# A change to a kernel

A Trainium2 kernel in Tile. Each change is traced through the code before it is run; then its result is given, and at the end why.

## The inputs

From the reference program:

~~~python
D_MODEL = 2048
BATCH = 1
SEQ = 256
DEPTH = 2
CHUNK = 64
N_META = 16
N_MIXERS = 2
N_MLA = (DEPTH + N_MIXERS - 1) // N_MIXERS
N_LRU = DEPTH // N_MIXERS
MLA_HEADS = 16
Q_LORA = 512
KV_LORA = 512
QK_NOPE = 128
QK_ROPE = 64
V_HEAD = 128
ROPE_THETA = 10000.0
Q_BLOCK = 128
D_RNN = D_MODEL
RNN_BLOCKS = 16
RNN_BW = D_RNN // RNN_BLOCKS
CONV_W = 4
LRU_C = 8.0
D_FF = -(-8 * D_MODEL // (3 * 256)) * 256
RMS_EPS = 1e-6
NEG_BIG = -1e30
kernel_name = 'hybrid_mla_rglru_streaming_trunk'
~~~

The reference program's inputs, by name, type and shape:

~~~text
x: float32 [1, 256, 2048]
meta_tokens: float32 [16, 2048]
norm_mix: float32 [2, 2048]
norm_ffn: float32 [2, 2048]
norm_final: float32 [2048]
mla_w_in: float32 [1, 2048, 1088]
mla_q_norm: float32 [1, 512]
mla_kv_norm: float32 [1, 512]
mla_w_uq: float32 [1, 512, 3072]
mla_w_ukv: float32 [1, 512, 4096]
mla_w_o: float32 [1, 2048, 2048]
lru_w_in: float32 [1, 2048, 4096]
lru_conv_w: float32 [1, 4, 2048]
lru_conv_b: float32 [1, 2048]
lru_w_gate_a: float32 [1, 16, 128, 128]
lru_b_gate_a: float32 [1, 16, 128]
lru_w_gate_x: float32 [1, 16, 128, 128]
lru_b_gate_x: float32 [1, 16, 128]
lru_lambda: float32 [1, 2048]
lru_w_o: float32 [1, 2048, 2048]
ffn_w_gu: float32 [2, 2048, 11264]
ffn_w_down: float32 [2, 5632, 2048]
~~~

## The kernel

This version passes the check below.

~~~python
from contextlib import ExitStack
import numpy as np
import concourse.bass as bass
import concourse.tile as tile
from concourse import mybir
from concourse._compat import with_exitstack
F32 = mybir.dt.float32
F32R = mybir.dt.float32r
AF = mybir.ActivationFunctionType
ALU = mybir.AluOpType
P = 128
D = 2048
KD = D // P
SEQ = 256
META = 16
T = SEQ + META
CHUNK = 64
HEADS = 16
LORA = 512
KL = LORA // P
NOPE = 128
ROPE = 64
VH = 128
DFF = 5632
NF = DFF // P
CONV_W = 4
EPS = 1e-6
NEG = -1e30
SCALE = (NOPE + ROPE) ** -0.5
LRU_C = 8.0
FGROUPS = [(0, 16), (16, 32), (32, 44)]
LRU_GROUP = 4
QA, QB, QC = 0, META, META + 2 * CHUNK
VEC = {}
_n = 0
for _name, _w in [("gm0", KD), ("gf0", KD), ("gm1", KD), ("gf1", KD), ("gfin", KD),
                  ("qn", KL), ("kvn", KL), ("cw", CONV_W * KD), ("cb", KD),
                  ("ba", KD), ("bx", KD), ("lam", KD)]:
    VEC[_name] = _n
    _n += _w
NVEC = _n
CST = {}
_n = 0
for _name, _w in [("id", P), ("km", 2)]:
    CST[_name] = (_n, _n + _w)
    _n += _w
NCST = _n
RAW_BUFS = 6
W_BUFS = 6
@with_exitstack
def trunk(ctx: ExitStack, tc: tile.TileContext, a: dict):
    nc = tc.nc
    ctx.enter_context(tc.manual_schedule())
    cpool = ctx.enter_context(tc.tile_pool(name="cpool", bufs=1))
    xpool = ctx.enter_context(tc.tile_pool(name="xpool", bufs=1))
    wpool = ctx.enter_context(tc.tile_pool(name="wpool", bufs=3))
    tmp = ctx.enter_context(tc.tile_pool(name="tmp", bufs=2))
    ps_acc = ctx.enter_context(tc.tile_pool(name="ps_acc", bufs=4, space=bass.MemoryType.PSUM))
    vec = cpool.tile([P, NVEC], F32, name="vec")
    cst = cpool.tile([P, NCST], F32, name="cst")
    ones = cpool.tile([P, P], F32, name="ones")
    nc.gpsimd.memset(ones, 1.0)
    def v(name, i=0, n=1):
        c = VEC[name] + i
        return vec[:, c:c + n]
    def c(name):
        lo, hi = CST[name]
        return cst[:, lo:hi]
    ident = c("id")
    specs = []
    def add(ap, idx, cuts=None):
        base = len(specs)
        for i in idx:
            n = ap.shape[2]
            cc = cuts or (0, n // 2, n)
            for lo, hi in zip(cc, cc[1:]):
                specs.append((ap[i][:, lo:hi], hi - lo))
        return base
    b_win = add(a["w_in"], range(2 * KL + 1))
    b_att = len(specs)
    for j in range(HEADS // 2):
        add(a["w_att"], [j], [P * KL * x for x in (0, 2, 4, 5, 7)])
    b_wo = add(a["w_o"], range(KD))
    def add_ffn(l):
        gb, db = [], []
        for g, (f0, f1) in enumerate(FGROUPS):
            gb.append(add(a["w_gu"], range((l * NF + f0) * 2, (l * NF + f1) * 2)))
            db.append(add(a[f"w_dn{g}"], range(l * KD, (l + 1) * KD)))
        return gb, db
    ffn0 = add_ffn(0)
    b_xb, b_yb = {}, {}
    for n0 in range(0, KD, LRU_GROUP):
        for e, d in enumerate((b_xb, b_yb)):
            for n in range(n0, n0 + LRU_GROUP):
                d[n] = add(a["w_lin"], [2 * n + e])
    b_lo = add(a["w_lo"], range(KD))
    ffn1 = add_ffn(1)
    RAW, W, GATE = {}, {}, {}
    def tt(name, tag=None, bufs=None, n=T, dt=F32, pool=None):
        return (pool or tmp).tile([P, n], dt, tag=tag or name, name=name, bufs=bufs)
    def split(src, xh, xl):
        nc.scalar.copy(xh, src)
        nc.vector.tensor_tensor(xl, src, xh.bitcast(F32), op=ALU.subtract)
    def split_x(src, g, x, lo=0):
        xh, xl = x[0], x[1]
        nc.scalar.activation(xh[:, lo:], src[:, lo:], AF.Copy, scale=g)
        nc.vector.scalar_tensor_tensor(xl[:, lo:], src[:, lo:], g, xh[:, lo:].bitcast(F32),
                                       op0=ALU.mult, op1=ALU.subtract)
    def load(i):
        if i < len(specs):
            ap, n = specs[i]
            RAW[i] = wpool.tile([P, n], F32, tag="raw", name=f"raw{i}", bufs=RAW_BUFS)
            nc.sync.dma_start(out=RAW[i], in_=ap)
    def split_hi(i):
        if i < len(specs):
            W[i] = [wpool.tile([P, specs[i][1]], F32R, tag="wh", name=f"wh{i}", bufs=W_BUFS), None]
            nc.scalar.copy(W[i][0], RAW[i])
    def split_lo(i):
        if i < len(specs):
            wl = W[i][1] = wpool.tile([P, specs[i][1]], F32R, tag="wl", name=f"wl{i}", bufs=W_BUFS)
            nc.vector.tensor_tensor(wl, RAW.pop(i), W[i][0].bitcast(F32), op=ALU.subtract)
    def done(i):
        W.pop(i)
        split_hi(i + W_BUFS)
        split_lo(i + W_BUFS - 1)
        load(i + W_BUFS - 1 + RAW_BUFS)
    def mm3(ps, w, off, xs, ks, first, last, t0=0, both=False):
        wh, wl = w
        for j, k in enumerate(ks):
            x = xs[k]
            lo = (off + j) * P
            if both:
                nc.tensor.matmul(ps, lhsT=wh[:, lo:lo + P], rhs=x.both[:, :, t0:T], start=(k == first), stop=False)
                nc.tensor.matmul(ps[:, :T - t0], lhsT=wl[:, lo:lo + P], rhs=x[0][:, t0:T], start=False,
                                 stop=(k == last))
                continue
            xh, xl = x[0][:, t0:T], x[1][:, t0:T]
            nc.tensor.matmul(ps, lhsT=wh[:, lo:lo + P], rhs=xh, start=(k == first), stop=False)
            nc.tensor.matmul(ps, lhsT=wh[:, lo:lo + P], rhs=xl, start=False, stop=False)
            nc.tensor.matmul(ps, lhsT=wl[:, lo:lo + P], rhs=xh, start=False, stop=(k == last))
    def product(ps, i, xs, nk, t0=0, both=False, between=None):
        out = ps if both else ps[:, :T - t0]
        mm3(out, W[i], 0, xs, range(nk // 2), 0, nk - 1, t0, both)
        done(i)
        if between is not None:
            between()
        mm3(out, W[i + 1], 0, xs, range(nk // 2, nk), 0, nk - 1, t0, both)
    def acc_tile(name):
        return ps_acc.tile([P, 512], F32, tag="acc", name=name)
    class SumSq:
        def __init__(self, name, lo=0):
            self.name, self.lo = name, lo
            self.parts = {}
            self.n = 0
        def add(self, src, e=0):
            lo = self.lo
            square = nc.scalar.square
            if e == 2:
                square = lambda o, i: nc.gpsimd.tensor_tensor(o, i, i, op=ALU.mult)
            if e not in self.parts:
                acc = tt(f"ss{e}_{self.name}", tag="ssacc", bufs=2)
                self.parts[e] = acc[:, lo:]
                square(self.parts[e], src[:, lo:])
            else:
                sq = tt("sq", bufs=2)
                square(sq[:, lo:], src[:, lo:])
                eng = nc.vector if e == 1 else nc.gpsimd
                eng.tensor_tensor(self.parts[e], self.parts[e], sq[:, lo:], op=ALU.add)
            self.n += 1
        def newton(self, var, y, q):
            nc.vector.reciprocal(q, var)
            nc.scalar.activation(y, q, AF.Sqrt)
            nc.vector.tensor_tensor(q, y, y, op=ALU.mult)
            nc.vector.tensor_tensor(q, q, var, op=ALU.mult)
            nc.vector.tensor_scalar(q, q, -0.5, 1.5, op0=ALU.mult, op1=ALU.add)
        def variance(self, out, ps):
            nc.vector.tensor_scalar(out, ps, 1.0 / (self.n * P), EPS, op0=ALU.mult, op1=ALU.add)
        def rstd(self, out, pool, tag):
            lo = self.lo
            ps = pool.tile([P, 512], F32, tag=tag, name=f"ssps_{self.name}")
            accs = list(self.parts.values())
            for i, acc in enumerate(accs):
                nc.tensor.matmul(ps[:, lo:T], lhsT=ones, rhs=acc, start=(i == 0), stop=(i == len(accs) - 1))
            var, y, q = (tt(t, bufs=1)[:, lo:] for t in ("var", "rsy", "rsq"))
            self.variance(var, ps[:, lo:T])
            self.newton(var, y, q)
            nc.vector.tensor_tensor(out[:, lo:], y, q, op=ALU.mult)
        def rstd_soon(self, out, pool, tag):
            lo = self.lo
            NQ = -(-(T - lo) // P)
            NQ += (T - lo) % NQ != 0
            n = (T - lo) // NQ
            ps = pool.tile([P, 512], F32, tag=tag, name=f"ssps_{self.name}")
            accs = list(self.parts.values())
            for j in range(NQ):
                for i, acc in enumerate(accs):
                    nc.tensor.matmul(ps[:n, T + j:T + j + 1], lhsT=acc[:, j * n:(j + 1) * n], rhs=ones[:, 0:1],
                                     start=(i == 0), stop=(i == len(accs) - 1))
            var, y, q = (tt(t, n=4, bufs=1)[:n, :NQ] for t in ("vars", "rsys", "rsqs"))
            self.variance(var, ps[:n, T:T + NQ])
            self.newton(var, y, q)
            nc.vector.tensor_tensor(y, y, q, op=ALU.mult)
            diag = tt("diag", bufs=1)[:n, :NQ * n].rearrange("p (j t) -> p j t", j=NQ)
            nc.vector.tensor_tensor(diag, ident[:n, None, :n].broadcast_to([n, NQ, n]),
                                    y[:, :, None].broadcast_to([n, NQ, n]), op=ALU.mult)
            def end():
                nc.tensor.matmul(ps[:, lo:T], lhsT=ones[:n], rhs=diag, start=True, stop=True)
                nc.scalar.copy(out[:, lo:], ps[:, lo:T])
                return ps[:, lo:T]
            return end
    class Pair:
        def __init__(self, pool, name, tag=None, bufs=None):
            self.both = pool.tile([P, 2, T], F32R, name=name, tag=tag or name, bufs=bufs)
        def __getitem__(self, i):
            return self.both[:, i, :]
    def total(ps):
        low = tt("low", n=SEQ, bufs=2)
        nc.scalar.copy(low, ps[:, SEQ:2 * SEQ])
        return low, ps[:, :SEQ]
    hall = xpool.tile([P, KD, T], F32, name="hall")
    h = [hall[:, k, :] for k in range(KD)]
    X = [Pair(xpool, f"x{k}") for k in range(KD)]
    Y = [Pair(xpool, f"y{k}") for k in range(2 * KL)]
    rstd = xpool.tile([P, T], F32, name="rstd")
    half = KD // 2
    M0 = 3
    for i in range(2 * M0):
        RAW[i] = wpool.tile([P, half * P], F32, tag="raw", name=f"raw{i}", bufs=RAW_BUFS)
        W[i] = [wpool.tile([P, half * P], F32R, tag=t, name=f"{t}{i}", bufs=W_BUFS) for t in ("wh", "wl")]
    nc.sync.dma_start(out=vec, in_=a["vec"])
    parts = [(0, 1), (1, 3), (3, 5), (5, 8), (8, 12), (12, 16)]
    for k0, k1 in parts:
        i, b = divmod(k0, half)
        sl = slice(b * P, (b + k1 - k0) * P)
        nc.sync.dma_start(out=hall[:, k0:k1, :], in_=a["hT"][:, k0:k1, :])
        for j in range(i, 2 * M0, 2):
            nc.sync.dma_start(out=RAW[j][:, sl], in_=specs[j][0][:, sl])
    for i in range(2 * M0, RAW_BUFS):
        load(i)
    nc.sync.dma_start(out=cst, in_=a["cst"])
    warm = acc_tile("warm")
    for i in range(8):
        nc.tensor.matmul(warm[:, :P], lhsT=ones, rhs=ones, start=True, stop=True)
    ss = SumSq("n0")
    LATE = (3, 6, 9, 11, 13, 15)
    first = [acc_tile(f"win{m}") for m in range(M0)]
    for k0, k1 in parts:
        i, b = divmod(k0, half)
        sl = slice(b * P, (b + k1 - k0) * P)
        split(RAW[i][:, sl], W[i][0][:, sl], W[i][1][:, sl])
        for k in range(k0, k1):
            split_x(h[k], v("gm0", k), X[k])
            if k not in LATE:
                ss.add(h[k], 2)
        for j in range(i + 2, 2 * M0, 2):
            split(RAW[j][:, sl], W[j][0][:, sl], W[j][1][:, sl])
        for m in range(M0):
            mm3(first[m][:, :T], W[i + 2 * m], b, X, range(k0, k1), 0, KD - 1)
    for i in range(W_BUFS):
        RAW.pop(i)
        load(i + RAW_BUFS)
    def refill(i):
        W.pop(i)
        split_hi(i + W_BUFS)
        if i:
            split_lo(i + W_BUFS - 1)
            load(i + W_BUFS - 1 + RAW_BUFS)
    refill(0)
    refill(1)
    for k in LATE:
        ss.add(h[k], 1)
    nc.vector.tensor_tensor(ss.parts[2], ss.parts[2], ss.parts.pop(1), op=ALU.add)
    refill(2)
    att = ctx.enter_context(ExitStack())
    apool = att.enter_context(tc.tile_pool(name="apool", bufs=1))
    ps_s = att.enter_context(tc.tile_pool(name="ps_s", bufs=2, space=bass.MemoryType.PSUM))
    CQ, CK = Y[:KL], Y[KL:]
    cst2 = apool.tile([P, 2, T], F32, name="cst2")
    nc.sync.dma_start(out=cst2, in_=a["rope"])
    rstd_q = apool.tile([P, T], F32, name="rstd_q")
    rstd_k = apool.tile([P, T], F32, name="rstd_k")
    cosq = apool.tile([P, T], F32, name="cosq")
    sinq = apool.tile([P, T], F32, name="sinq")
    kr = [apool.tile([P, T], F32, name=f"kr{i}") for i in range(2)]
    NST = 3
    mxs = [apool.tile([P, 3], F32, name=f"mxs{i}") for i in range(NST)]
    sms = [apool.tile([P, 3], F32, name=f"sms{i}") for i in range(NST)]
    for t in mxs + sms:
        nc.gpsimd.memset(t, 1.0)
    def rope(ps, cs, sn, out):
        sw = tt("sw", bufs=2, pool=apool)
        nc.scalar.copy(sw[0:64], ps[64:128, :T])
        nc.scalar.copy(sw[64:128], ps[0:64, :T])
        nc.vector.tensor_tensor(out, ps[:, :T], cs, op=ALU.mult)
        nc.gpsimd.tensor_tensor(sw, sw, sn, op=ALU.mult)
        nc.gpsimd.tensor_tensor(out, out, sw, op=ALU.add)
    krs = []
    ssc = {"q": SumSq("cq"), "k": SumSq("ck")}
    def win_out(m, ps):
        cc = tt(f"cc{m}", tag="cc", bufs=4, pool=apool)
        nc.vector.tensor_tensor(cc, ps[:, :T], rstd, op=ALU.mult)
        return cc
    def win_split(m, cc):
        which = "q" if m < KL else "k"
        split_x(cc, v("qn" if which == "q" else "kvn", m % KL), Y[m])
        ssc[which].add(cc)
    def win_rope(ps):
        cosk, sink = tt("cosk", bufs=1, pool=apool), tt("sink", bufs=1, pool=apool)
        nc.gpsimd.tensor_tensor(cosk, cst2[:, 0, :], rstd, op=ALU.mult)
        nc.gpsimd.tensor_tensor(sink, cst2[:, 1, :], rstd, op=ALU.mult)
        krf = tt("krf", bufs=1, pool=apool)
        rope(ps, cosk, sink, krf)
        krs.append(krf)
    first.append(acc_tile(f"win{M0}"))
    b = b_win + 2 * M0
    mm3(first[M0][:, :T], W[b], 0, X, range(half), 0, KD - 1)
    end = ss.rstd_soon(rstd, ps_s, "s")
    refill(3)
    mm3(first[M0][:, :T], W[b + 1], 0, X, range(half, KD - 2), 0, KD - 1)
    end()
    mm3(first[M0][:, :T], W[b + 1], half - 2, X, range(KD - 2, KD), 0, KD - 1)
    ccs = [win_out(m, ps) for m, ps in enumerate(first)]
    for m, cc in enumerate(ccs):
        win_split(m, cc)
        if m < 2:
            refill(4 + m)
    done(b)
    done(b + 1)
    for m in range(M0 + 1, 2 * KL + 1):
        ps = acc_tile(f"win{m}")
        b = b_win + 2 * m
        product(ps, b, X, KD)
        if m == 2 * KL:
            end = ssc["k"].rstd_soon(rstd_k, ps_s, "s")
            win_rope(ps)
        else:
            win_split(m, win_out(m, ps))
        done(b + 1)
        if m == KL + 1:
            ssc["q"].rstd(rstd_q, ps_s, "s")
            nc.gpsimd.tensor_tensor(cosq, cst2[:, 0, :], rstd_q, op=ALU.mult)
            nc.gpsimd.tensor_tensor(sinq, cst2[:, 1, :], rstd_q, op=ALU.mult)
    qT, qrT, kT, vT, probs = {}, {}, {}, {}, {}
    def project(hd, w, off, xs, rs, tag, bufs):
        ps = acc_tile(f"{tag}{hd}")
        mm3(ps[:, :T], w, off, xs, range(KL), 0, KL - 1)
        if tag == "qr":
            out = tt(f"qr{hd}", tag=tag, bufs=bufs, pool=apool)
            rope(ps, cosq, sinq, out)
            return out
        out = tt(f"{tag}{hd}", tag=tag, bufs=bufs, pool=apool)
        nc.vector.tensor_tensor(out, ps[:, :T], rs, op=ALU.mult)
        return out
    TILES = [(QA, QB), (QB, QC), (QC, T)]
    def scores(hd):
        j, e = divmod(hd, 2)
        ps = ps_s.tile([P, 512], F32, tag="s", name=f"s{hd}")
        out = []
        off = 0
        for q0, q1 in TILES[::-1]:
            rows, nk = q1 - q0, q1
            sc = ps[:rows, off:off + nk]
            off += nk
            nc.tensor.matmul(sc, lhsT=qT[hd][:, q0:q1], rhs=kT[hd][:, :nk], start=True, stop=False)
            nc.tensor.matmul(sc, lhsT=qrT[j][:, q0:q1], rhs=kr[e][:, :nk], start=False, stop=True)
            out.append(sc)
        return out[::-1]
    def softmax_in(hd, sc):
        mx, sm = mxs[hd % NST], sms[hd % NST]
        pr = []
        for i in (2, 1, 0):
            rows, nk = sc[i].shape
            if i:
                blk = sc[i][:CHUNK, nk - CHUNK:nk]
                nc.vector.tensor_scalar(blk, blk, NEG, None, op0=ALU.add)
            nc.vector.reduce_max(mx[:rows, i:i + 1], sc[i], axis=mybir.AxisListType.X)
        nc.vector.tensor_scalar(mx, mx, -SCALE, None, op0=ALU.mult)
        for i in (2, 1, 0):
            rows, nk = sc[i].shape
            p = apool.tile([P, nk], F32, tag=f"p{i}", name=f"p{i}_{hd}", bufs=2)
            nc.scalar.activation(p[:rows], sc[i], AF.Exp, bias=mx[:rows, i:i + 1], scale=SCALE,
                                 accum_out=sm[:rows, i:i + 1])
            pr.append(p)
        probs[hd] = pr[::-1]
    def softmax_out(hd):
        sm = sms[hd % NST]
        nc.vector.reciprocal(sm, sm)
        for i, (q0, q1) in enumerate(TILES):
            rows = q1 - q0
            p = probs[hd][i]
            nc.vector.tensor_scalar(p[:rows], p[:rows], sm[:rows, i:i + 1], None, op0=ALU.mult)
    def transposes(hd):
        pa, pb, pc = probs.pop(hd)
        vv = vT.pop(hd)
        t1 = ps_s.tile([P, 512], F32, tag="t1", name=f"t1_{hd}", bufs=1)
        t2 = ps_s.tile([P, 512], F32, tag="t2", name=f"t2_{hd}", bufs=1)
        def tr(out, in_):
            n = in_.shape[0]
            nc.tensor.transpose(out, in_, ident[:n, :n])
        tr(t1[:, 0:128], vv[:, QB:QC])
        tr(t2[:, 0:128], vv[:, QC:T])
        tr(t2[:META, 128:256], vv[:, QA:QB])
        tr(t1[:, 128:256], pb[:, QB:QC])
        tr(t1[:, 256:384], pc[:, QB:QC])
        tr(t1[:, 384:512], pc[:, QC:T])
        tr(t2[:META, 256:384], pb[:, QA:QB])
        tr(t2[:META, 384:512], pc[:, QA:QB])
        ta = acc_tile(f"pv{hd}")
        tr(ta[:META, 384:384 + META], pa[:META, QA:QB])
        s1 = apool.tile([P, 512], F32, tag="s1", name=f"s1_{hd}", bufs=2)
        s2 = apool.tile([P, P], F32, tag="s2", name=f"s2_{hd}", bufs=2)
        s3 = apool.tile([META, P + T], F32, tag="s3", name=f"s3_{hd}", bufs=2)
        nc.scalar.copy(s3[:, 0:P], t2[:META, 128:256])
        nc.scalar.copy(s3[:, P + QB:P + T], t2[:META, 256:512])
        nc.scalar.copy(s2, t2[:, 0:128])
        nc.scalar.copy(s1, t1)
        nc.scalar.copy(s3[:, P:P + QB], ta[:META, 384:384 + META])
        return ta, s1, s2, s3
    def pv(hd, st):
        ps, s1, s2, s3 = st
        nc.tensor.matmul(ps[:, QA:T], lhsT=s3[:, 0:P], rhs=s3[:, P:P + T], start=True, stop=False)
        nc.tensor.matmul(ps[:, QB:T], lhsT=s1[:, 0:128], rhs=s1[:, 128:384], start=False, stop=False)
        nc.tensor.matmul(ps[:, QC:T], lhsT=s2, rhs=s1[:, 384:512], start=False, stop=True)
        split(ps[:, :T], X[hd][0], X[hd][1])
    for step in range(HEADS):
        j, e = divmod(step, 2)
        iq, ik = b_att + 4 * j + 2 * e, b_att + 4 * j + 2 * e + 1
        st = None
        if step >= 2:
            st = transposes(step - 2)
        if step >= 1:
            softmax_in(step - 1, scores(step - 1))
        qT[step] = project(step, W[iq], 0, CQ, rstd_q, "q", 2)
        if step >= 1:
            softmax_out(step - 1)
        if e == 0:
            qrT[j] = project(j, W[iq], KL, CQ, None, "qr", 2)
        if step == 0:
            for i in range(2):
                nc.scalar.activation(kr[i], krs[0], AF.Copy, scale=c("km")[:, i:i + 1])
            end()
        done(iq)
        kT[step] = project(step, W[ik], 0, CK, rstd_k, "k", 2)
        if st is not None:
            pv(step - 2, st)
        vT[step] = project(step, W[ik], KL, CK, rstd_k, "v", 3)
        done(ik)
    half = HEADS // 2
    st = transposes(HEADS - 2)
    softmax_in(HEADS - 1, scores(HEADS - 1))
    pend = [acc_tile(f"lr{b_wo}_{m}") for m in range(2)]
    def part(m, k0, k1):
        i = b_wo + 2 * m + k0 // half
        mm3(pend[m][:, :T], W[i], k0 % half, X, range(k0, k1), 0, HEADS - 1)
    part(0, 0, half)
    done(b_wo)
    softmax_out(HEADS - 1)
    pv(HEADS - 2, st)
    part(0, half, HEADS - 2)
    st = transposes(HEADS - 1)
    part(1, 0, half)
    pv(HEADS - 1, st)
    part(1, half, HEADS - 2)
    part(0, HEADS - 2, HEADS)
    part(1, HEADS - 2, HEADS)
    att.close()
    bpool = ctx.enter_context(tc.tile_pool(name="bpool", bufs=2))
    ps_x = ctx.enter_context(tc.tile_pool(name="ps_x", bufs=4, space=bass.MemoryType.PSUM))
    for k in range(2 * KL, KD):
        Y.append(Pair(bpool, f"y{k}", bufs=1))
    def linear_residual(base, xs, nk, gname, out, ss_, lo, pend=()):
        for m in range(KD):
            b = base + 2 * m
            if m < len(pend):
                ps, both = pend[m], False
            else:
                ps = acc_tile(f"lr{base}_{m}")
                both = lo > 0 and not (out is None and m == KD - 1)
                product(ps, b, xs, nk, lo, both)
            if both:
                low, high = total(ps)
                nc.gpsimd.tensor_tensor(h[m][:, lo:], low, h[m][:, lo:], op=ALU.add)
                nc.vector.tensor_tensor(h[m][:, lo:], high, h[m][:, lo:], op=ALU.add)
            else:
                nc.vector.tensor_tensor(h[m][:, lo:], ps[:, :T - lo], h[m][:, lo:], op=ALU.add)
            if out is not None:
                split_x(h[m], v(gname, m), out[m], lo=lo)
            if ss_ is not None:
                last = out is None and m == KD - 1
                ss_.add(h[m], 1 if last else 0)
                if out is None and not last:
                    nc.scalar.activation(h[m][:, lo:], h[m][:, lo:], AF.Copy, scale=v(gname, m))
            if m < len(pend):
                done(b if m else b + 1)
            if m >= len(pend) or m:
                done(b + 1)
    ss = SumSq("f0")
    linear_residual(b_wo, X, HEADS, "gf0", Y, ss, 0, pend)
    def ffn(bases, ss_, gnext, out, lo):
        gb, db = bases
        for g, (f0, f1) in enumerate(FGROUPS):
            for i in range(f1 - f0):
                b = gb[g] + 4 * i
                ps = acc_tile(f"g{b}")
                product(ps, b, Y, KD, lo, lo > 0)
                if g == 0 and i == 0:
                    ss_.rstd(rstd, ps_x, "gate")
                gs = tt("gs", tag="ys", bufs=4, pool=bpool)
                sl = tt("sl", tag="sg0", bufs=4, pool=bpool)
                if lo:
                    low, high = total(ps)
                    nc.vector.tensor_tensor(gs[:, lo:], high, low, op=ALU.add)
                    nc.gpsimd.tensor_tensor(gs[:, lo:], gs[:, lo:], rstd[:, lo:], op=ALU.mult)
                else:
                    nc.vector.tensor_tensor(gs, ps[:, :T], rstd, op=ALU.mult)
                nc.scalar.activation(sl[:, lo:], gs[:, lo:], AF.Silu)
                nc.gpsimd.tensor_tensor(sl[:, lo:], sl[:, lo:], rstd[:, lo:], op=ALU.mult)
                done(b + 1)
                ps = acc_tile(f"u{b}")
                product(ps, b + 2, Y, KD, lo, lo > 0)
                hid = tt("hid", tag="sg1", bufs=4, pool=bpool)
                if lo:
                    low, high = total(ps)
                    nc.vector.tensor_tensor(hid[:, lo:], high, low, op=ALU.add)
                    nc.vector.tensor_tensor(hid[:, lo:], hid[:, lo:], sl[:, lo:], op=ALU.mult)
                else:
                    nc.vector.tensor_tensor(hid, ps[:, :T], sl, op=ALU.mult)
                split(hid[:, lo:], X[i][0][:, lo:], X[i][1][:, lo:])
                done(b + 3)
            last = g == len(FGROUPS) - 1
            nss = SumSq(f"n{db[g]}", lo) if last else None
            linear_residual(db[g], X, f1 - f0, gnext if last else None, out if last else None, nss, lo)
        return nss
    c8 = cpool.tile([P, KD], F32, name="c8")
    nc8 = cpool.tile([P, KD], F32, name="nc8")
    def decay_rates():
        z = tt("z", n=KD, bufs=1)
        e1 = tt("e1", n=KD, bufs=1)
        e2 = tt("e2", n=KD, bufs=1)
        sp = tt("sp", n=KD, bufs=1)
        nc.vector.tensor_scalar(z, v("lam", 0, KD), -1.0, None, op0=ALU.mult)
        nc.scalar.activation(e1, z, AF.Abs)
        nc.scalar.activation(e1, e1, AF.Exp, scale=-1.0)
        nc.vector.tensor_scalar(e2, e1, 2.0, None, op0=ALU.add)
        nc.vector.reciprocal(e2, e2)
        nc.vector.tensor_tensor(e1, e1, e2, op=ALU.mult)
        nc.vector.tensor_tensor(e2, e1, e1, op=ALU.mult)
        NT = 9
        nc.vector.tensor_scalar(sp, e2, 1.0 / (2 * NT + 1), 1.0 / (2 * NT - 1), op0=ALU.mult, op1=ALU.add)
        for i in range(NT - 2, -1, -1):
            nc.vector.tensor_tensor(sp, sp, e2, op=ALU.mult)
            nc.vector.tensor_scalar(sp, sp, 1.0 / (2 * i + 1), None, op0=ALU.add)
        nc.vector.tensor_tensor(sp, sp, e1, op=ALU.mult)
        nc.vector.tensor_scalar(z, z, 0.0, None, op0=ALU.max)
        nc.vector.scalar_tensor_tensor(sp, sp, 2.0, z, op0=ALU.mult, op1=ALU.add)
        nc.vector.tensor_scalar(c8, sp, LRU_C, None, op0=ALU.mult)
        nc.vector.tensor_scalar(nc8, sp, -LRU_C, None, op0=ALU.mult)
    decay_rates()
    ss = ffn(ffn0, ss, "gm1", Y, 0)
    LO = META
    xcs, xsp, sig, yss, a2 = {}, {}, {}, {}, {}
    pads = [bpool.tile([P, T + CONV_W - 1], F32, name=f"pad{i}", bufs=1) for i in range(2)]
    for t in pads:
        nc.gpsimd.memset(t[:, :CONV_W - 1], 0.0)
    def conv(n, ps):
        xb = pads[n % 2]
        nc.vector.tensor_tensor(xb[:, CONV_W - 1:], ps[:, :T], rstd, op=ALU.mult)
        xc = tt(f"xc{n}", tag="xc", bufs=4, pool=bpool)
        nc.scalar.activation(xc, xb[:, CONV_W - 1:], AF.Identity, scale=v("cw", (CONV_W - 1) * KD + n),
                             bias=v("cb", n))
        for i in range(CONV_W - 1):
            nc.vector.scalar_tensor_tensor(xc, xb[:, i:i + T], v("cw", i * KD + n), xc, op0=ALU.mult, op1=ALU.add)
        xcs[n] = xc
    def gate_load(n):
        if n < KD:
            RAW["gate", n] = wpool.tile([P, 2 * P], F32, tag="gr", name=f"gr{n}", bufs=3)
            nc.sync.dma_start(out=RAW["gate", n], in_=a["w_gate"][n])
    def gate_split(n):
        GATE[n] = [wpool.tile([P, 2 * P], F32R, tag=t, name=f"{t}{n}", bufs=2) for t in ("gh", "gl")]
        split(RAW.pop(("gate", n)), *GATE[n])
    def conv_split(n):
        xsp[n] = [tt(f"{t}{n}", tag=t, dt=F32R, pool=bpool) for t in ("xch", "xcl")]
        split(xcs[n], *xsp[n])
    def gates(n):
        (xch, xcl), (gh, gl) = xsp.pop(n), GATE.pop(n)
        out = []
        for e, bname in enumerate(("ba", "bx")):
            ps = ps_x.tile([P, 512], F32, tag="gate", name=f"gate{n}_{e}")
            lo = e * P
            nc.tensor.matmul(ps[:, :T], lhsT=gh[:, lo:lo + P], rhs=xch, start=True, stop=False)
            nc.tensor.matmul(ps[:, :T], lhsT=gh[:, lo:lo + P], rhs=xcl, start=False, stop=False)
            nc.tensor.matmul(ps[:, :T], lhsT=gl[:, lo:lo + P], rhs=xch, start=False, stop=True)
            s = tt(f"sg{e}_{n}", tag=f"sg{e}", bufs=4, pool=bpool)
            nc.scalar.activation(s, ps[:, :T], AF.Sigmoid, bias=v(bname, n))
            out.append(s)
        nc.gpsimd.tensor_tensor(out[1], out[1], xcs[n], op=ALU.mult)
        sig[n] = out
    def tanhs(ns):
        for n in ns:
            nc.scalar.activation(xcs[n], sig[n][0], AF.Tanh, scale=c8[:, n:n + 1])
    def exps(ns):
        for n in ns:
            nc.scalar.activation(sig[n][0], sig[n][0], AF.Exp, scale=nc8[:, n:n + 1])
        for n in ns:
            a2[n] = tt(f"a2_{n}", tag="a2", bufs=4, pool=bpool)
            nc.gpsimd.tensor_tensor(a2[n], sig[n][0], sig[n][0], op=ALU.mult)
    def powers(ns):
        for n in ns:
            nc.vector.scalar_tensor_tensor(xcs[n], a2[n], 1.0, xcs[n], op0=ALU.add, op1=ALU.mult)
    def roots(ns):
        for n in ns:
            nc.scalar.activation(xcs[n], xcs[n], AF.Sqrt)
    def scans(ns):
        for n in ns:
            nc.vector.tensor_tensor(sig[n][1], xcs[n], sig[n][1], op=ALU.mult)
            nc.vector.tensor_tensor_scan(xcs[n], sig[n][0], sig[n][1], 0.0, op0=ALU.mult, op1=ALU.add)
    def merge(ns, eng):
        for n in ns:
            nc.scalar.activation(yss[n][:, LO:], yss[n][:, LO:], AF.Gelu_apprx_tanh)
            eng.tensor_tensor(yss[n][:, LO:], yss[n][:, LO:], xcs[n][:, LO:], op=ALU.mult)
    def out_split(ns):
        for n in ns:
            split(yss[n][:, LO:], X[n][0][:, LO:], X[n][1][:, LO:])
    ends = []
    gate_load(0)
    gate_load(1)
    for n0 in range(0, KD, LRU_GROUP):
        ns = range(n0, n0 + LRU_GROUP)
        for slot in range(2 * LRU_GROUP):
            n = n0 + slot % LRU_GROUP
            left = slot < LRU_GROUP
            ps = acc_tile(f"{'xb' if left else 'yb'}{n}")
            i = (b_xb if left else b_yb)[n]
            def between(slot=slot):
                if n0 + slot == 0:
                    ends.append(ss.rstd_soon(rstd, ps_x, "gate"))
                if 2 <= slot < 2 + LRU_GROUP:
                    gates(n0 + slot - 2)
                if slot == LRU_GROUP + 1:
                    tanhs(ns)
                if slot == LRU_GROUP + 2:
                    powers(ns)
                if slot == LRU_GROUP + 3:
                    scans(ns)
                    merge(ns[:-1], nc.gpsimd)
            both = not left and slot < 2 * LRU_GROUP - 1
            product(ps, i, Y, KD, 0 if left else LO, both, between)
            if 1 <= slot <= LRU_GROUP:
                conv_split(n - 1 if left else n0 + LRU_GROUP - 1)
            if n == 0 and left:
                ends.pop()()
            if left:
                conv(n, ps)
                gate_load(n + 2)
                gate_split(n)
            else:
                yss[n] = ys = tt(f"ys{n}", tag="ys", bufs=4, pool=bpool)
                if both:
                    low, high = total(ps)
                    nc.vector.tensor_tensor(ys[:, LO:], high, low, op=ALU.add)
                    nc.gpsimd.tensor_tensor(ys[:, LO:], ys[:, LO:], rstd[:, LO:], op=ALU.mult)
                else:
                    nc.vector.tensor_tensor(ys[:, LO:], ps[:, :SEQ], rstd[:, LO:], op=ALU.mult)
            if slot == LRU_GROUP + 1:
                exps(ns)
            if slot == LRU_GROUP + 2:
                roots(ns)
            if slot == LRU_GROUP + 3:
                out_split(ns[:-1])
                merge(ns[-1:], nc.vector)
                out_split(ns[-1:])
            done(i + 1)
    ss = SumSq("f1", LO)
    linear_residual(b_lo, X, KD, "gf1", Y, ss, LO)
    ss = ffn(ffn1, ss, "gfin", None, LO)
    scale = ss.rstd_soon(rstd, ps_x, "gate")()
    m = KD - 1
    nc.scalar.activation(h[m][:, LO:], h[m][:, LO:], AF.Copy, scale=v("gfin", m))
    cuts = [0, 1, 3, 6, 9, 12, 16]
    for q, (k0, k1) in enumerate(zip(cuts, cuts[1:])):
        ot = wpool.tile([P, k1 - k0, SEQ], F32, tag="raw", name=f"ot{q}", bufs=RAW_BUFS)
        eng, r = (nc.vector, scale) if q != 4 else (nc.gpsimd, rstd[:, LO:])
        eng.tensor_tensor(ot, hall[:, k0:k1, LO:], r[:, None, :].broadcast_to([P, k1 - k0, SEQ]), op=ALU.mult)
        nc.sync.dma_start(out=a["out"][:, k0:k1, :], in_=ot)
def _tiles(w, cols):
    k = w.shape[0] // P
    w = w[:, cols] if cols is not None else w
    m = w.shape[1] // P
    return np.ascontiguousarray(w.reshape(k, P, m, P).transpose(2, 1, 0, 3).reshape(m, P, k * P))
def _cols(x):
    return x.reshape(-1, P).T
def _rope():
    pos = np.arange(T, dtype=np.float32)
    inv = (np.float32(10000.0) ** (-np.arange(0, ROPE, 2, dtype=np.float32) / np.float32(ROPE))).astype(np.float32)
    ang = (pos[None, :] * inv[:, None]).astype(np.float32)
    j = np.arange(P) % 32
    sign = np.where(np.arange(P) < 64, np.float32(-1), np.float32(1))
    return np.stack([np.cos(ang)[j], np.sin(ang)[j] * sign[:, None]], 1).astype(np.float32)
def _constants():
    cst = np.zeros((P, NCST), np.float32)
    cst[:, slice(*CST["id"])] = np.eye(P, dtype=np.float32)
    km = ((np.arange(P) // 32) % 2)
    lo, hi = CST["km"]
    cst[:, lo] = km == 0
    cst[:, lo + 1] = km == 1
    return cst
def _pack(i):
    hT = np.concatenate([i["meta_tokens"], i["x"][0]], 0).T.reshape(KD, P, T).transpose(1, 0, 2)
    vec = np.concatenate(
        [_cols(i["norm_mix"][0]), _cols(i["norm_ffn"][0]), _cols(i["norm_mix"][1]), _cols(i["norm_ffn"][1]),
         _cols(i["norm_final"]), _cols(i["mla_q_norm"][0]), _cols(i["mla_kv_norm"][0]),
         _cols(i["lru_conv_w"][0].reshape(-1)), _cols(i["lru_conv_b"][0]),
         _cols(i["lru_b_gate_a"][0].reshape(-1)), _cols(i["lru_b_gate_x"][0].reshape(-1)),
         _cols(i["lru_lambda"][0])], 1)
    kr = 2 * LORA + np.arange(ROPE)
    dup = np.concatenate([kr[:32], kr[:32], kr[32:], kr[32:]])
    win_cols = np.concatenate([np.arange(2 * LORA), dup])
    uq = []
    hw = NOPE + ROPE
    for j in range(HEADS // 2):
        a_, b_ = 2 * j * hw, (2 * j + 1) * hw
        ra, rb = a_ + NOPE + np.arange(ROPE), b_ + NOPE + np.arange(ROPE)
        uq += [a_ + np.arange(NOPE), np.concatenate([ra[:32], rb[:32], ra[32:], rb[32:]]), b_ + np.arange(NOPE)]
    uq = _tiles(i["mla_w_uq"][0], np.concatenate(uq)).reshape(HEADS // 2, 3, P, KL * P)
    ukv = _tiles(i["mla_w_ukv"][0], None).reshape(HEADS // 2, 4, P, KL * P)
    att = np.concatenate([uq[:, :2], ukv[:, :2], uq[:, 2:], ukv[:, 2:]], 1)
    att = att.transpose(0, 2, 1, 3).reshape(HEADS // 2, P, 7 * KL * P)
    ga = i["lru_w_gate_a"][0]
    gx = i["lru_w_gate_x"][0]
    gate = np.stack([ga, gx], 1).transpose(0, 2, 1, 3).reshape(KD, P, 2 * P)
    lin = i["lru_w_in"][0].reshape(D, 2, KD, P).transpose(0, 2, 1, 3).reshape(D, 2 * D)
    gu, dn = [], [[], [], []]
    for l in range(2):
        gu.append(_tiles(i["ffn_w_gu"][l].reshape(D, 2, NF, P).transpose(0, 2, 1, 3).reshape(D, 2 * DFF), None))
        for g, (f0, f1) in enumerate(FGROUPS):
            dn[g].append(_tiles(i["ffn_w_down"][l][f0 * P:f1 * P], None))
    out = {
        "hT": hT, "vec": vec, "cst": _constants(), "rope": _rope(),
        "w_in": _tiles(i["mla_w_in"][0], win_cols),
        "w_att": att,
        "w_o": _tiles(i["mla_w_o"][0], None),
        "w_gu": np.concatenate(gu), "w_lin": _tiles(lin, None), "w_gate": gate,
        "w_lo": _tiles(i["lru_w_o"][0], None),
    }
    for g in range(3):
        out[f"w_dn{g}"] = np.concatenate(dn[g])
    return {k: np.ascontiguousarray(x) for k, x in out.items()}
def kernel(**inputs):
    import concourse.bacc as bacc
    from concourse.bass_utils import run_bass_kernel_spmd
    nc = bacc.Bacc("TRN2", target_bir_lowering=False, num_devices=1)
    packed = _pack({k: np.asarray(x) for k, x in inputs.items()})
    arrays, aps = {}, {}
    for name, x in packed.items():
        arrays[f"in_{name}"] = x
        aps[name] = nc.dram_tensor(f"in_{name}", x.shape, mybir.dt.from_np(x.dtype), kind="ExternalInput").ap()
    aps["out"] = nc.dram_tensor("out_0", (P, KD, SEQ), F32, kind="ExternalOutput").ap()
    with tile.TileContext(nc) as tc:
        trunk(tc, aps)
    r = run_bass_kernel_spmd(nc, [arrays], core_ids=[0])
    got = np.asarray(r.results[0]["out_0"])
    return np.ascontiguousarray(got.transpose(2, 1, 0).reshape(1, SEQ, D))
~~~

## The check

Each version is built for the chip and then run in the instruction-level simulator with its race detector on. The run must end, and the outputs must be finite and agree with the reference within bounds. A version can fail by a data race, a semaphore race, a deadlock, NaN or inf, wrong values, a read of memory that it has not written, or a refusal by the build. The simulator fills memory that was never written with NaN and refuses most reads of bytes that still belong to an earlier tile. Tile gives a tile its slot at its first write; tiles of one tag take their slots in the order in which the code first writes them, while other ready work may be reordered; a deadlock over slots is found when the kernel is built. The race detector takes semaphore waits and drains, with what follows from them, as order. Queue order serves between TensorE's matmuls and transposes, except in the row-tile case below; on another engine it does not order a compute instruction's write after an earlier compute instruction's read, whatever the distance. It also counts as data races, when nothing orders them, two engines on one PSUM bank and 32-partition quadrant, reads included; two matmuls from different row tiles of one tiling mode into one bank and quadrant; and two Pool instructions in which different Q7 cores both read or both write the same 16 partitions, the cores being counted from each operand's start partition. A wait on an engine's compute instruction covers its earlier compute instructions. Most reads of SBUF or PSUM bytes last written under another tensor's name are refused, padding included.

## Change 1, to the kernel above

~~~diff
--- before.py
+++ after.py
@@ -282,6 +282,8 @@
     cosq = apool.tile([P, T], F32, name="cosq")
     sinq = apool.tile([P, T], F32, name="sinq")
     kr = [apool.tile([P, T], F32, name=f"kr{i}") for i in range(2)]
+    krh = apool.tile([P, T], F32R, name="krh")
+    krl = [apool.tile([P, T], F32R, name=f"krl{i}") for i in range(2)]
     NST = 3
     mxs = [apool.tile([P, 3], F32, name=f"mxs{i}") for i in range(NST)]
     sms = [apool.tile([P, 3], F32, name=f"sms{i}") for i in range(NST)]
@@ -297,7 +299,7 @@
     krs = []
     ssc = {"q": SumSq("cq"), "k": SumSq("ck")}
     def win_out(m, ps):
-        cc = tt(f"cc{m}", tag="cc", bufs=4, pool=apool)
+        cc = tt(f"cc{m}", tag="v", bufs=3, pool=apool)
         nc.vector.tensor_tensor(cc, ps[:, :T], rstd, op=ALU.mult)
         return cc
     def win_split(m, cc):
@@ -305,10 +307,10 @@
         split_x(cc, v("qn" if which == "q" else "kvn", m % KL), Y[m])
         ssc[which].add(cc)
     def win_rope(ps):
-        cosk, sink = tt("cosk", bufs=1, pool=apool), tt("sink", bufs=1, pool=apool)
+        cosk, sink = (tt(t, tag=t[-1], bufs=2, pool=apool) for t in ("cosq", "sink"))
         nc.gpsimd.tensor_tensor(cosk, cst2[:, 0, :], rstd, op=ALU.mult)
         nc.gpsimd.tensor_tensor(sink, cst2[:, 1, :], rstd, op=ALU.mult)
-        krf = tt("krf", bufs=1, pool=apool)
+        krf = tt("krf", tag="qr", bufs=2, pool=apool)
         rope(ps, cosk, sink, krf)
         krs.append(krf)
     first.append(acc_tile(f"win{M0}"))
@@ -344,13 +346,31 @@
     def project(hd, w, off, xs, rs, tag, bufs):
         ps = acc_tile(f"{tag}{hd}")
         mm3(ps[:, :T], w, off, xs, range(KL), 0, KL - 1)
+        out = tt(f"{tag}{hd}", tag=tag, bufs=bufs, pool=apool)
         if tag == "qr":
-            out = tt(f"qr{hd}", tag=tag, bufs=bufs, pool=apool)
             rope(ps, cosq, sinq, out)
-            return out
-        out = tt(f"{tag}{hd}", tag=tag, bufs=bufs, pool=apool)
-        nc.vector.tensor_tensor(out, ps[:, :T], rs, op=ALU.mult)
+        else:
+            nc.vector.tensor_tensor(out, ps[:, :T], rs, op=ALU.mult)
         return out
+    def two(src, tag, bufs):
+        n = src.shape[1]
+        ids.append(tag)
+        ab = [apool.tile([P, n], F32R, tag=f"{tag}{i}", name=f"{tag}{i}_{len(ids)}", bufs=bufs) for i in range(2)]
+        nc.scalar.copy(ab[0], src)
+        nc.gpsimd.tensor_tensor(ab[1], src, ab[0].bitcast(F32), op=ALU.subtract)
+        return ab
+    ids = []
+    q2, k2, qr2 = {}, {}, {}
+    def two_rope(j):
+        src = qrT[j][:, QC:T]
+        for e in range(2):
+            t = apool.tile([P, T - QC], F32R, tag=f"qq{e}", name=f"qq{e}_{j}", bufs=2)
+            nc.scalar.copy(t, src)
+            for r in (0, 64):
+                own, other = r + 32 * e, r + 32 * (1 - e)
+                nc.vector.tensor_tensor(t[other:other + 32], src[own:own + 32], t[own:own + 32].bitcast(F32),
+                                        op=ALU.subtract)
+            qr2[2 * j + e] = t
     TILES = [(QA, QB), (QB, QC), (QC, T)]
     def scores(hd):
         j, e = divmod(hd, 2)
@@ -361,9 +381,15 @@
             rows, nk = q1 - q0, q1
             sc = ps[:rows, off:off + nk]
             off += nk
+            out.append(sc)
+            if q0 == QC:
+                (qh, ql), (kh, kl), qq = q2.pop(hd), k2.pop(hd), qr2.pop(hd)
+                prods = [(qh, kh), (qh, kl), (ql, kh), (qq, krh), (qq, krl[e])]
+                for i, (l, r) in enumerate(prods):
+                    nc.tensor.matmul(sc, lhsT=l, rhs=r, start=(i == 0), stop=(i == len(prods) - 1))
+                continue
             nc.tensor.matmul(sc, lhsT=qT[hd][:, q0:q1], rhs=kT[hd][:, :nk], start=True, stop=False)
             nc.tensor.matmul(sc, lhsT=qrT[j][:, q0:q1], rhs=kr[e][:, :nk], start=False, stop=True)
-            out.append(sc)
         return out[::-1]
     def softmax_in(hd, sc):
         mx, sm = mxs[hd % NST], sms[hd % NST]
@@ -431,16 +457,25 @@
         if step >= 1:
             softmax_in(step - 1, scores(step - 1))
         qT[step] = project(step, W[iq], 0, CQ, rstd_q, "q", 2)
+        q2[step] = two(qT[step][:, QC:T], "q2", 2)
         if step >= 1:
             softmax_out(step - 1)
         if e == 0:
             qrT[j] = project(j, W[iq], KL, CQ, None, "qr", 2)
         if step == 0:
+            end()
+            krf, rest = krs[0], tt("krr", tag="k", bufs=2, pool=apool)
+            nc.scalar.copy(krh, krf)
             for i in range(2):
-                nc.scalar.activation(kr[i], krs[0], AF.Copy, scale=c("km")[:, i:i + 1])
-            end()
+                nc.scalar.activation(kr[i], krf, AF.Copy, scale=c("km")[:, i:i + 1])
+            nc.gpsimd.tensor_tensor(rest, krf, krh.bitcast(F32), op=ALU.subtract)
+            for i in range(2):
+                nc.gpsimd.tensor_scalar(krl[i], rest, c("km")[:, i:i + 1], None, op0=ALU.mult)
         done(iq)
         kT[step] = project(step, W[ik], 0, CK, rstd_k, "k", 2)
+        k2[step] = two(kT[step], "k2", 2)
+        if e == 0:
+            two_rope(j)
         if st is not None:
             pv(step - 2, st)
         vT[step] = project(step, W[ik], KL, CK, rstd_k, "v", 3)
~~~

### Trace

1. The hunks, in order.
- New single tiles `krh` [128,272] F32R and `krl[0..1]` [128,272] F32R in `apool`.
- `win_out`: `cc` moves from tag "cc", bufs 4, to tag "v", bufs 3.
- `win_rope`: `cosk` to tag "q", `sink` to tag "k", `krf` to tag "qr", each bufs 2.
- `project`: the tile call is merged. New `two` (tags q20/q21, k20/k21, bufs 2) and `two_rope` (tags qq0/qq1, bufs 2).
- `scores`: the QC block becomes five F32R matmuls, and `out.append` moves up.
- Step loop: calls to `two` and `two_rope`. At step 0, `end()` moves up and `krr` (tag "k"), `krh` and `krl` are filled.

2. Space for the new tiles. `krh` and `krl` take 3 x 1088 = 3264 bytes, q2 2 x 2 x 512 = 2048, k2 2 x 2 x 1088 = 4352, qq 2 x 2 x 512 = 2048: 11712 bytes. Removed are 4352 for "cc" and 3264 for `cosk`, `sink` and `krf`.
- Outside `apool`: `cpool` about 2048, `xpool` 17408 + 34816 + 17408 + 1088 = 70720, `wpool` 18 x 4096 + 7168 = 80896, `tmp` about 11104. The sum is 164768.
- `apool` afterwards: 8896 (`cst2`, six rows, the statistics) + 2176 (`sw`) + 6528 (q, qr, k) + 3264 (v) + 3456 (p0 to p2) + 8320 (s1 to s3) + 11712 = 44352.
- Total 209120, against about 208 KiB = 212992 by the Trainium skill's SBUF page. `bpool`, opened after `att.close()`, already reaches about 45760 on the same base. Space closes.

3. Tag "v" for `cc`. The first use is `ccs = [win_out(m, ps) for m, ps in enumerate(first)]`. `first` begins with `M0 = 3` tiles and gets `first.append(acc_tile(f"win{M0}"))`, so it holds four.
- m = 0: `nc.vector.tensor_tensor(cc, ...)` writes cc0 into slot 0. m = 1: cc1, slot 1. m = 2: cc2, slot 2.
- m = 3: cc3 needs a fourth slot, and the tag has three. It needs the release of cc0.
- Who reads cc0? Only `win_split(0, cc)`, in the loop after the list is complete: a ScalarE activation, then `nc.vector.scalar_tensor_tensor` in `split_x`, then a ScalarE square in `ssc[which].add`.

4. Question: can those readers run before the write of cc3? The ScalarE readers sit on another queue. The middle reader is a VectorE instruction written after cc3's write on the same engine. VectorE is strict FIFO by the Trainium skill's TensorE page, which gives partial reordering to TensorE only. In the written order VectorE stands at cc3's write for slot 0, and slot 0 is freed only after the `scalar_tensor_tensor` behind it. That is a cycle of one engine with itself.
- Could the instruction order be changed while building? The kernel enters `tc.manual_schedule()`, which by its name keeps the written order. If other ready work were pulled ahead, the read of cc0 could precede cc3 and break the cycle. The printed lines do not show the inside of that mode, so this stays as the only escape.
- Later trips, m = 4 to 7, call `win_split(m, win_out(m, ps))`, so each cc is read directly after its write. Three slots serve there. The list of four is the only place that needs four at once, and the old bufs=4 equalled that count.

5. The other reused tags.
- "k", bufs 2: `sink` slot 0, `krr` slot 1, k0 slot 0, k1 slot 1. `sink` is read inside `win_rope`, `krr` by the two `krl` writes at step 0, and k0 by `scores(0)` at step 1 before k1 and k2 appear.
- "q": `cosk` slot 0, q0 slot 1, q1 slot 0. `cosk` is finished in `rope`.
- "qr": `krf` slot 0, qr0 slot 1, qr1 at step 2 slot 0. The last reads of `krf` are at step 0. Each predecessor is read in earlier lines, so these close.

6. New pairs. `q2[step]` is written at step hd and popped by `scores(hd)` at step hd+1. qq for heads 2j and 2j+1 is written at step 2j and read at steps 2j+1 and 2j+2, and `two_rope(j+1)` comes after `scores` in step 2j+2. `scores(15)` comes after the loop, with q2, k2 and qr2 all filled. Two buffers suffice.

7. Values in `two_rope`. For e = 0, `own` = 0 and 64, `other` = 32 and 96. `t` starts as the rounded `src`, and the other rows are replaced by the own head's remainder. `dup` repeats each rope half over both 32-row groups, so `qq`·`krh` gives (qh + ql)·kh. `krl[e]` is masked by "km", so `qq`·`krl[e]` gives qh·kl for the own rows only. For e = 1 the groups swap. Each VectorE subtract reads both SBUF inputs at the same start partition, so the two-quadrant hang condition of the Trainium skill's VectorE page is not met.

8. Legality and PSUM. The new GpSimd operands are all SBUF tiles, `qT`, `kT`, `krf`, `rest` and `krl` among them. The five matmuls write [128,272] from column 0 of one bank, with start on the first only, and finish before the next block's start clears bits. The `out` order is unchanged. `end()` writes `rstd_k` before the k projection reads it. These close.

9. Weighing. The new arithmetic, tags and space hold. The one fault is four live `cc` tiles on a three-slot tag: cc3's write waits for a VectorE read placed behind it. It is met in the input projection, before any attention work, on every schedule that keeps the written order. The forecast is a slot deadlock, found at the build. The remaining doubt is whether the builder may hoist the reader of cc0.

Verdict before the run: it deadlocks (chance of passing: 20 in 100).

### Result

The version deadlocked.

~~~text
DeadlockException: Deadlock detected!
Tile cc3_552 (needed by I-553, InstTensorTensor from kernel.py::303) is waiting for a slot of tag 'v' of pool 'apool' (bufs=3); all of that tag's slots are held by cc0_546, cc1_548, cc2_550.
Tile raw15_562 (needed by I-563, InstDMACopy from kernel.py::113) is waiting for a slot of tag 'raw' of pool 'wpool' (bufs=6); all of that tag's slots are held by raw10_407, raw11_409, raw12_417, raw13_441, raw14_518, raw9_405.
If the tiles on a line above must be live at the same time, raise bufs= for their tag or give some of them another tag.
  line 793, in kernel: with tile.TileContext(nc) as tc:
~~~

## Trying a fix

Steps 3 and 4 found it: cc3 waits at the line 303 multiply for a slot of tag "v" (bufs=3), held by cc0, cc1, cc2. raw15 likely waits only downstream, in refill(4). Both users of tag "v" need four slots, as old "cc" had.

~~~diff
--- before.py
+++ after.py
@@ -300,5 +300,5 @@
     ssc = {"q": SumSq("cq"), "k": SumSq("ck")}
     def win_out(m, ps):
-        cc = tt(f"cc{m}", tag="v", bufs=3, pool=apool)
+        cc = tt(f"cc{m}", tag="v", bufs=4, pool=apool)
         nc.vector.tensor_tensor(cc, ps[:, :T], rstd, op=ALU.mult)
         return cc
@@ -479,5 +479,5 @@
         if st is not None:
             pv(step - 2, st)
-        vT[step] = project(step, W[ik], KL, CK, rstd_k, "v", 3)
+        vT[step] = project(step, W[ik], KL, CK, rstd_k, "v", 4)
         done(ik)
     half = HEADS // 2
~~~

Four slots hold cc0 to cc3; cc4 onward and the v tiles reuse slots whose readers are all written earlier. The extra 1088 bytes raise apool from 44352 to 45440, below the 45760 of bpool on the same base, so space holds. The other reused tags have their readers before the next writer of the same slot. What remains is a fault in the new F32R score products that the deadlock hid, which looks unlikely. Chance of passing: 87 in 100.

The patched version passed the check.

The pass confirms that four slots on tag "v" end the deadlock, and bears out the new F32R products in the simulator; the patched version was not run on a chip. The patch cures the fault, keeps the change whole and gives up 1088 bytes. "Both users of tag "v" need four slots" is false: only the cc list does. Splitting cc0 before cc3's write is another place to mend.

## Why change 1 failed

The check's text gives the rule that a tile takes its slot at its first write. That a slot comes back only after all accessors of its tile is how Tile generates releases. In the written order, a write placed ahead of a needed reader on its own engine therefore cannot get the slot. Before the change, `tag="cc", bufs=4` protected the four-tile list.

On a chip. The build stops while the instructions are being ordered, so no program exists and nothing reaches a chip.

The trace in hindsight. Steps 3 and 4 decided it. The doubt left in step 4, whether the reader might be hoisted under `tc.manual_schedule()`, rested on a guess about the mode's inside; the result settles that no such move saved the version. Step 2's totals recount: 164768 + 44352 = 209120, and the fourth slot brings this to 210208.

Step 9 says "The new arithmetic, tags and space hold"; apart from the slot count of tag "v", the patched version bears this out for the simulator.

To carry over. When tiles move to a tag with fewer buffers, look in the written order for a read of an earlier tile that stands behind a later tile's write on the same engine, or that otherwise waits for that write. Where that order is kept, the later tile and every earlier one that has such a read then need a slot each. A list that writes all its tiles on one engine before that engine reads the first is such a case.
